# A change to a kernel

A Trainium2 kernel in raw Bass. Each change is traced through the code before it is run; then its result is given, and at the end why.

## The inputs

From the reference program:

~~~python
D_MODEL = 1024
BATCH = 1
SEQ = 256
DEPTH = 2
GRID_W = 64
CTX_LEN = 256
A_HEAD_DIM = 64
A_HEADS = D_MODEL // (2 * A_HEAD_DIM)
A_KV_HEADS = A_HEADS // 4
WINDOW = 128
A_BLOCK = WINDOW
ROPE_BASE = 10000.0
ROPE_AXIS = A_HEAD_DIM // 2
B_DV = 64
B_DK = B_DV // 2
B_HEADS = D_MODEL // (4 * B_DV)
GLA_RANK = 16
GLA_TAU = 16.0
GLA_CHUNK = 16
C_DH = 64
C_HEADS = D_MODEL // (4 * C_DH)
MLSTM_CHUNK = 64
MLSTM_CONV = 3
A_OUT = A_HEADS * A_HEAD_DIM
A_KV = A_KV_HEADS * A_HEAD_DIM
B_KW = B_HEADS * B_DK
B_VW = B_HEADS * B_DV
C_W = C_HEADS * C_DH
MIX_WIDTH = A_OUT + B_VW + C_W
IN_SPLITS = (A_OUT, A_KV, A_KV, B_KW, B_KW, B_VW, B_VW, GLA_RANK, GLA_RANK, C_W, C_W, C_W, 4 * C_HEADS, C_W)
IN_WIDTH = A_OUT + 2 * A_KV + 2 * B_KW + 2 * B_VW + 2 * GLA_RANK + 4 * C_W + 4 * C_HEADS
D_FF = 2816
FFN_RES = 0.5
N_MOD = 9
EPS = 1e-6
kernel_name = 'hybrid_headgroup_diffusion_block'
_drawn_inputs = setup_inputs
def setup_inputs(seed: int = 0) -> dict:
    key = jax.random.key(seed)
    ks = jax.random.split(key, 24)
    def nrm(k, shape, s):
        return jax.random.normal(k, shape, jnp.float32) * s
    n_l = DEPTH
    return {
        'x': nrm(ks[0], (BATCH, SEQ, D_MODEL), 1.0),
        'c': nrm(ks[1], (BATCH, D_MODEL), 1.0),
        'ctx': nrm(ks[2], (BATCH, CTX_LEN, D_MODEL), 1.0),
        'c_ctx': nrm(ks[3], (D_MODEL,), 1.0),
        'ada_w': nrm(ks[4], (n_l, D_MODEL, N_MOD * D_MODEL), D_MODEL ** -0.5),
        'ada_b': nrm(ks[5], (n_l, N_MOD * D_MODEL), 0.02),
        'norm_g': 1.0 + nrm(ks[6], (n_l, 6, D_MODEL), 0.02),
        'ffn1_wg': nrm(ks[7], (n_l, D_MODEL, D_FF), D_MODEL ** -0.5),
        'ffn1_wu': nrm(ks[8], (n_l, D_MODEL, D_FF), D_MODEL ** -0.5),
        'ffn1_wd': nrm(ks[9], (n_l, D_FF, D_MODEL), D_FF ** -0.5),
        'ffn2_wg': nrm(ks[10], (n_l, D_MODEL, D_FF), D_MODEL ** -0.5),
        'ffn2_wu': nrm(ks[11], (n_l, D_MODEL, D_FF), D_MODEL ** -0.5),
        'ffn2_wd': nrm(ks[12], (n_l, D_FF, D_MODEL), D_FF ** -0.5),
        'w_in': nrm(ks[13], (n_l, D_MODEL, IN_WIDTH), D_MODEL ** -0.5),
        'b_in': nrm(ks[14], (n_l, IN_WIDTH), 0.02),
        'w_out': nrm(ks[15], (n_l, MIX_WIDTH, D_MODEL), MIX_WIDTH ** -0.5),
        'attn_sink': nrm(ks[16], (n_l, A_HEADS), 0.5),
        'gla_w_alpha': nrm(ks[17], (n_l, 2, GLA_RANK, B_KW), GLA_RANK ** -0.5),
        'gla_b_alpha': nrm(ks[18], (n_l, 2, B_KW), 0.1),
        'gla_norm': 1.0 + nrm(ks[19], (n_l, B_VW), 0.02),
        'mlstm_conv': nrm(ks[20], (n_l, MLSTM_CONV, 2 * C_W), MLSTM_CONV ** -0.5),
        'mlstm_f_bias': jnp.linspace(3.0, 6.0, C_HEADS, dtype=jnp.float32) + nrm(ks[21], (n_l, 2, C_HEADS), 0.1),
        'mlstm_norm': 1.0 + nrm(ks[22], (n_l, C_W), 0.02),
    }
def setup_inputs(seed=0):
    import zlib
    import numpy as np
    out = dict(_drawn_inputs(seed))
    spreads = {}
    factors = {}
    for name, (base, spread) in spreads.items():
        noise = np.random.default_rng([zlib.crc32(name.encode()), seed]).standard_normal(out[name].shape)
        drawn = base * np.exp(spread * noise) if base else spread * noise
        out[name] = jnp.asarray(drawn.astype(out[name].dtype))
    for name, factor in factors.items():
        out[name] = (out[name] * factor).astype(out[name].dtype)
    return out
~~~

## The kernel

This version passes the check below. Parts that the changes do not touch are left out, as marked.

~~~python
import math
from contextlib import ExitStack
import concourse.bass as bass
from concourse import mybir
ALU = mybir.AluOpType
ACT = mybir.ActivationFunctionType
F32 = mybir.dt.float32
F32R = mybir.dt.float32r
U32 = mybir.dt.uint32
AX_X = mybir.AxisListType.X
P = 128
DM = 1024
KT = DM // P
# ... lines 14 to 36 left out
A_HEADS, A_DIM, A_GROUPS = 8, 64, 2
B_HEADS, B_DK, B_DV = 4, 32, 64
C_HEADS, C_DIM = 4, 64
RANK, TAU = 16, 16.0
FFN_RES = 0.5
# ... lines 42 to 49 left out
T_SMALL, T_GK, T_GQ, T_GV, T_K, T_V, T_Q, T_MQ, T_MK, T_GG, T_OG, T_MV = 0, 1, 2, 3, 5, 6, 7, 11, 13, 15, 17, 19
# ... lines 51 to 57 left out
GATE_ROW = 32
# ... lines 59 to 90 left out
def hybrid_block_kernel(nc, x, c, ctx_in, c_ctx, ada_w, ada_b, norm_g, ffn1_wg, ffn1_wu, ffn1_wd, ffn2_wg, ffn2_wu,
# ... lines 92 to 94 left out
    with ExitStack() as stack:
# ... lines 96 to 112 left out
        H = own("H", [P, KT, TOK])
# ... lines 114 to 125 left out
        tmp_a = [own(f"tmp_a{i}", [P, TOK]) for i in range(2)]
        tmp_b = [own(f"tmp_b{i}", [P, TOK]) for i in range(2)]
        sq_sum = tmp_b[0]
        RSTD_AT = cursor[0]
        rstd = own("rstd", [P, TOK])
        ident = own("ident", [P, P])
        ones = own("ones", [P, 1])
# ... lines 133 to 137 left out
        eps_col = own("eps_col", [P, 1])
# ... lines 139 to 146 left out
        (rows_x, rows_c, *rest) = overlay(HT_AT, HT_SIZE, [
            ("rows_x", [P, TT, DM], F32), ("rows_c", [2 * KT, P], F32),
# ... lines 149 to 151 left out
        (proj, v_tok, vm_tok, y_tok, y_att, rot, cos, sin, band, level_mask, w_alpha, sink, gate_sel, f_bias,
         att_mask, gla_cum, a_col, em_col, row_max, neg_max, row_sum, sink_exp, neg_sink, c_den, ml_s) = overlay(HT_AT, HT_SIZE, [
             ("proj", [P, N_PROJ, TOK], F32), ("v_tok", [P, TT, 3 * P], F32),
             ("vm_tok", [P, TT, C_HEADS, C_DIM + 1], F32), ("y_tok", [P, TT, DM // 2], F32),
# ... lines 156 to 162 left out
        CUM_AT = HT_AT + N_PROJ * sized([P, TOK], F32) + sum(sized(t, F32) for t in (
            [P, TT, 3 * P], [P, TT, C_HEADS, C_DIM + 1], [P, TT, DM // 2], [P, Q_TILES, TOK], [P, P], [P, LAT], [P, LAT], [P, 2, P],
# ... lines 165 to 190 left out
        bank = [stack.enter_context(nc.psum_tensor(f"bank{i}", [P, 512], F32)) for i in range(8)]
# ... lines 192 to 204 left out
        ada_summed, ada_rows, ada_turned, mod_part, mod_done, pick_ready, tables = (
            sem(n) for n in ("ada_summed", "ada_rows", "ada_turned", "mod_part", "mod_done", "pick_ready", "tables"))
        (c_loaded, x_loaded, ones_ready, eps_ready, rows_cleared, rows_loaded, c_silu, c_turned, c_ready, x_turned, x_copied,
         rows_turned, vec_ready, out_turned, out_stored, mix_cleared, mix_loaded) = (
            sem(n) for n in ("c_loaded", "x_loaded", "ones_ready", "eps_ready", "rows_cleared", "rows_loaded", "c_silu",
# ... lines 210 to 218 stand in the diff
               "gla_xk", "gla_xq", "gla_ex", "gla_k", "gla_qs", "gla_mm", "gla_put_act", "gla_put", "gla_cx",
               "gla_cqk", "gla_cmm", "gla_cput", "gla_o", "gla_ln", "gla_sqrt", "conv", "conv_part", "conv_k", "qk_ready", "gate_mm",
               "gate_row", "gate_act", "gate_turned", "gate_col", "kq_done", "xg_ready", "w_ready",
               "p_ready", "num_done", "hid_step", "ml_ln", "ml_sqrt", "y_tok_ready", "yt_turned", "yt_full", "yt_hi", "yt_ready")
        norm = {n: sem(n) for n in NORM}
        gated = {n: sem(n) for n in GATED}
        post = {n: sem(n) for n in POST}
# ... lines 226 to 255 left out
        def products(acc, wh, wl, xh, xl, first, last):
            nc.tensor.matmul(acc, wh, xh, start=first, stop=False)
# ... lines 258 to 277 left out
            return n % 2, n // 2
        ffn_w = {0: (ffn1_wg, ffn1_wu, ffn1_wd), 1: (ffn2_wg, ffn2_wu, ffn2_wd)}
        first_unit = {}
        for n, (kind, layer, _, _) in enumerate(units):
            first_unit.setdefault((kind, layer), n)
        def second_unit(layer, q):
# ... lines 284 to 289 stand in the diff
        OUT_ORDER = (4, 5, 0, 1, 2, 3, 6, 7)
        def groups(T):
            return [(0, 0), (1, 2)] + ([(2, 2)] if T == TOK else [])
        def pair_done(T, h, grp, d):
            if T == TOK:
                return 6 * h + 2 * grp + d + 1
# ... lines 296 to 298 left out
        def _(sp):
            sp.dma_start(rows_c[0:KT, :], c.rearrange("a (k p) -> (a k) p", p=P)).then_inc(c_loaded, 16)
            sp.dma_start(rows_c[KT:2 * KT, :], c_ctx.rearrange("(k p) -> k p", p=P)).then_inc(c_loaded, 16)
            sp.dma_start(ident[:], k_ident).then_inc(c_loaded, 16)
# ... lines 303 to 308 left out
            def gate_up(layer, q):
                n0 = first_unit[f"gu{q}", layer]
                src = [w[layer].rearrange("(k p) f -> p k f", p=P) for w in ffn_w[q][0:2]]
                def body(i):
                    for j in range(2):
                        s, k = (n0 + j) % 2, (n0 + j) // 2 + i
                        wait(sp, lo_ready[s], k)
                        for w in range(2):
                            sp.dma_start(raw[s][:, w * DM:(w + 1) * DM].rearrange("p (k c) -> p k c", k=KT),
# ... lines 318 to 332 left out
            for layer in range(DEPTH):
# ... lines 334 to 337 left out
                for t in range(N_PROJ):
# ... lines 339 to 342 left out
                    half = raw[s][:, t % 2 * DM:(t % 2 + 1) * DM]
# ... lines 344 to 357 left out
                def spread(x):
# ... lines 359 to 361 left out
                    sp.dma_start(g_all[d][:, 0:T], g_rows[row:row + 1, 0:T].to_broadcast([P, T])).then_inc(g_loaded[d], 16)
                att_rows = w_out[layer][0:A_HEADS * A_DIM].rearrange("(g j d) f -> g d j f", g=A_GROUPS, j=Q_TILES)
                other_rows = w_out[layer][A_HEADS * A_DIM:DM].rearrange("(k p) f -> p k f", p=P)
# ... lines 365 to 388 left out
        def _(pool):
# ... lines 390 to 422 left out
            def mixer_constants(layer):
                pool.wait_ge(post["ss_done"], 3 * layer + 1)
# ... lines 425 to 429 left out
                for dst, src in ((rot[:], k_rot), (att_mask[:, 0, P:2 * P], k_band[0]), (att_mask[:, 1, 0:P], k_band[1]), (cos[:], k_cos), (sin[:], k_sin),
# ... lines 431 to 435 left out
                                 (sink[:], attn_sink[layer:layer + 1, :].to_broadcast([P, A_HEADS])),
# ... lines 437 to 439 left out
            def gla(layer):
                m, T = mixer, width(layer, 1)
                cum_f, cum_b = gla_cum[:, 0, 0:T], gla_cum[:, 1, 0:T]
                def exponents(lev):
# ... lines 444 to 449 left out
                    nc.gpsimd.tensor_tensor(xk[:, :, 0, :], f[:, :, 0, half - 1:half].to_broadcast(shape), f[:, :, 0, :],
                                            ALU.subtract).then_inc(m["gla_xk"], 1)
                    nc.gpsimd.tensor_tensor(xk[:, :, 1, :], b[:, :, 1, 0:1].to_broadcast(shape), b[:, :, 1, :],
                                            ALU.subtract).then_inc(m["gla_xk"], 1)
                    wait(pool, m["gla_qs"], lev - 1)
                    nc.gpsimd.tensor_tensor(xq[:, :, 1, :], f[:, :, 1, :], f[:, :, 0, half - 1:half].to_broadcast(shape),
                                            ALU.subtract).then_inc(m["gla_xq"], 1)
                    nc.gpsimd.tensor_tensor(xq[:, :, 0, :], b[:, :, 0, :], b[:, :, 1, 0:1].to_broadcast(shape),
# ... lines 458 to 460 left out
                for lev in range(len(LEVELS)):
# ... lines 462 to 465 left out
                    nc.gpsimd.tensor_tensor(gla_kq[lev % 2][:, 0, 0:T], proj[:, T_GK, 0:T], gla_x[lev % 2][:, 0, 0:T],
                                            ALU.mult).then_inc(m["gla_k"], 1)
            def convolution(layer, T):
# ... lines 469 to 474 left out
                for tap in (1, 0, 2):
                    for j in range(2):
                        w = vec2[layer][:, V_CONV + 4 * tap + j:V_CONV + 4 * tap + j + 1]
                        dst, src = view(qk_conv[:, j, 0:T], T), view(proj[:, T_MQ + j, 0:T], T)
                        if tap == 1:
                            nc.gpsimd.tensor_scalar(dst, src, w, None, ALU.mult).then_inc(m["conv"], 1)
# ... lines 481 to 484 left out
                        nc.gpsimd.tensor_scalar(part, src, w, None, ALU.mult).then_inc(m["conv_part"], 1)
# ... lines 486 to 488 left out
            def shifts(layer, T):
                m, NQ = mixer, T // P
                for x in range(2 * C_HEADS):
# ... lines 492 to 494 left out
                    nc.gpsimd.tensor_tensor(xg[d][:, 0:NQ, :], band[:, 1 - d, :].unsqueeze(1).to_broadcast([P, NQ, P]),
                                            g_all[d][:, 0:T].rearrange("p (a b) -> p a b", b=P), ALU.subtract).then_inc(m["xg_ready"], 1)
            nc.gpsimd.memset(ones[:], 1.0).then_inc(ones_ready, 1)
            nc.gpsimd.memset(silu_c[:], 0.0).then_inc(eps_ready, 1)
            nc.gpsimd.memset(eps_col[:], EPS).then_inc(eps_ready, 1)
# ... lines 500 to 508 left out
            pool.wait_ge(post["ss_done"], 2)
# ... lines 510 to 512 left out
            ada_run(BESIDE[1, 0])
            mixer_constants(1)
            gla(1)
            convolution(1, LAT)
            shifts(1, LAT)
        @block.scalar
# ... lines 519 to 525 stand in the diff
                    act.wait_ge(ada_summed, SET_OF[o] + 1)
                elif summed(o):
                    act.wait_ge(ada_added, pairs_before(o + 1))
                else:
                    slot, n = quarter(o, QUARTERS - 1)
                    act.wait_ge(ada_used[slot], n + 1)
                wait(act, ada_turned, SET_OF[o])
                nc.scalar.activation(ada_row[:], (sum_acc if summed(o) else ada_acc)[:], ACT.Copy).then_inc(ada_rows, 1)
            def norm_in(layer, q, z, T):
                for k in range(KT):
                    if z == 0:
                        act.wait_ge(x_copied, k + 1)
                    else:
                        act.wait_ge(post["h_added"], KT * (z - 1) + k + 1)
                    if k == KT // 2 and z > 0:
                        split_hi(act, second_unit(layer, q))
                    wait(act, norm["sq_used"], KT * z + k - 1)
                    nc.scalar.activation(tmp_a[k % 2][:, 0:T], H[:, k, 0:T], ACT.Square).then_inc(norm["sq_ready"], 1)
                mean_root(T, norm["sq_used"], norm["rms_ready"], KT * z + KT)
# ... lines 545 to 548 left out
                for k in range(KT):
                    act.wait_ge(norm["scaled"], KT * z + k + 1)
                    for st in range(T // LAT):
                        part = tmp_b[k % 2][:, st * LAT:(st + 1) * LAT]
                        ins = nc.scalar.activation(part, part, ACT.Identity, bias=mod[layer][:, 3 * q, k, st:st + 1],
                                                   scale=mod[layer][:, 3 * q + 1, k, st:st + 1])
                    ins.then_inc(norm["moded"], 1)
                    act.wait_ge(norm["moded"], KT * z + k + 1)
                    nc.scalar.activation(u_hi[:, k, 0:T], tmp_b[k % 2][:, 0:T], ACT.Copy).then_inc(norm["uhi_ready"], 1)
            def gate_up(layer, q, g, T):
                n0 = first_unit[f"gu{q}", layer]
                def body(i):
                    if (layer, q) in BESIDE and i >= 2 and i - 2 < SUMMED and last_of_set(BESIDE[layer, q][0] + i - 2):
                        ada_row_out(BESIDE[layer, q][0] + i - 2)
                    for j in range(2):
# ... lines 564 to 568 left out
                        nc.scalar.activation(tmp_a[j][:, 0:T], bank[2 * j][:, 0:T], ACT.Silu).then_inc(gated["silu_ready"], 1)
                        act.wait_ge(gated["prod_ready"], FT * g + f + 1)
                        nc.scalar.activation(ht_hi[:, f, 0:T], tmp_b[j][:, 0:T], ACT.Copy).then_inc(gated["hthi_ready"], 1)
                steps(act, FT // 2, body)
            def post_tile(dst, z, t, b, T):
                if t >= 2:
                    act.wait_ge(post["ysq_added"], (KT - 1) * z + t - 1)
                nc.scalar.activation(tmp_a[b][:, 0:T], bank[4 + b][:, 0:T], ACT.Square).then_inc(post["ysq_ready"], 1)
                nc.scalar.activation(dst[:, t, 0:T], bank[4 + b][:, 0:T], ACT.Copy).then_inc(post["y_ready"], 1)
            def down(layer, q, z, T):
# ... lines 579 to 589 left out
                mean_root(T, post["ss_done"], post["ss_rms"], z + 1)
            def project(layer, m, T):
                n0 = first_unit["in", layer]
                for t in range(N_PROJ):
# ... lines 594 to 597 left out
                    rows = P if t != T_SMALL else GATE_ROW + 4 * C_HEADS
# ... lines 599 to 604 left out
                    nc.scalar.activation(proj[0:rows, t, 0:Tt], bank[t % 2][0:rows, 0:Tt], ACT.Identity,
                                         bias=vec2[layer][0:rows, t:t + 1]).then_inc(m["proj_ready"], 1)
                    gla_after(t, layer, m, T)
            def gla_after(t, layer, m, T):
                lev = t + 1 - FIRST_LEVEL
                if t == 2:
# ... lines 611 to 616 left out
                    nc.scalar.activation(z, z, ACT.Exp, scale=-1.0).then_inc(m["gla_act"], 1)
                    act.wait_ge(m["gate_act"], 1)
                    nc.scalar.activation(g_b[:], g_b[:], ACT.Exp, scale=-1.0).then_inc(m["gate_act"], 1)
                    act.wait_ge(m["gla_act"], 2)
                    nc.scalar.activation(z, z, ACT.Ln, bias=1.0).then_inc(m["gla_act"], 1)
                    act.wait_ge(m["gate_act"], 2)
                    nc.scalar.activation(g_b[:], g_b[:], ACT.Ln, bias=1.0).then_inc(m["gate_act"], 1)
                elif 0 <= lev < len(LEVELS):
                    act.wait_ge(m["gla_xk"], 2 * lev + 2)
                    act.wait_ge(m["gla_xq"], 2 * lev + 2)
                    nc.scalar.activation(gla_x[lev % 2][:, :, 0:T], gla_x[lev % 2][:, :, 0:T], ACT.Exp,
                                         scale=1.0 / TAU).then_inc(m["gla_ex"], 1)
# ... lines 629 to 639 left out
                elif lev == len(LEVELS):
# ... lines 641 to 643 left out
                    for d in range(2):
                        nc.scalar.activation(gla_x[0][:, d, 0:LAT], gla_cum[:, d, 0:LAT], ACT.Exp, scale=1.0 / TAU)\
                            .then_inc(m["gla_cx"], 1)
                        nc.scalar.activation(gla_x[0][:, d, LAT:TOK], gla_cum[:, d, LAT:TOK], ACT.Exp, scale=-1.0 / TAU,
                                             bias=bt_col[:, d:d + 1]).then_inc(m["gla_cx"], 1)
# ... lines 649 to 665 left out
                elif t == ROPE_AT + 2:
# ... lines 667 to 669 left out
                    nc.scalar.activation(em_col[:].rearrange("p a b -> p (a b)"), bank[GATE_BANK][:, TT * 64:2 * TT * 64], ACT.Exp,
                                         scale=-1.0).then_inc(m["gate_col"], 1)
            def mixing(layer, m, T):
# ... lines 673 to 689 left out
                def decays(x):
# ... lines 691 to 697 left out
                    for grp in range(T // LAT):
                        at = 2 * grp
                        for si in range(2):
                            nc.scalar.activation(W[at][:, si, si * P:(si + 1) * P], xg[d][:, 2 * grp + si, :], ACT.Exp,
                                                 bias=a_col[:, 2 * grp + si, r:r + 1])
                        ti = 1 - d
                        nc.scalar.activation(W[at][:, d, ti * P:(ti + 1) * P],
                                             G[:, grp * LAT + ti * P:grp * LAT + (ti + 1) * P], ACT.Exp,
                                             bias=a_col[:, 2 * grp + d, r:r + 1], scale=-1.0)
                    for j in range(2):
                        last = nc.scalar.activation(W[1][:, j, :], G[:, 0:LAT], ACT.Exp,
                                                    bias=a_col[:, 2 + j, r:r + 1], scale=-1.0)
# ... lines 710 to 712 left out
                for i in range(N):
# ... lines 714 to 719 left out
                    for g in range(A_GROUPS):
# ... lines 721 to 723 left out
                        nc.scalar.activation(probs[i % 2][:, g, 0:W], scores, ACT.Exp, bias=neg_max[:, e:e + 1],
                                             scale=A_DIM ** -0.5, accum_out=row_sum[:, e:e + 1]).then_inc(m["exp_done"], 1)
# ... lines 726 to 737 left out
                nc.scalar.activation(ml_s[:, 2, :, 0:NQ], ml_s[:, 1, :, 0:NQ], ACT.Sqrt, bias=eps_col[:], scale=1.0 / 64)\
                    .then_inc(m["ml_sqrt"], 1)
                for f in OUT_ORDER:
# ... lines 741 to 743 left out
                    else:
                        act.wait_ge(m["yt_full"], f - 3)
                        src = tmp_b[f % 2][:, 0:T]
                    nc.scalar.activation(u_hi[:, f, 0:T], src, ACT.Copy).then_inc(m["yt_hi"], 1)
            def head_norm(m, buffers, ln, root, streams):
                ln_s = buffers[2]
                for g in range(streams):
                    act.wait_ge(m[ln], 6 * g + 5)
                    nc.scalar.activation(ln_s[:, 2, 8 * g:8 * g + 8], ln_s[:, 1, 8 * g:8 * g + 8], ACT.Sqrt,
                                         bias=eps_col[:], scale=1.0 / 64).then_inc(m[root], 1)
            def project_out(layer, z, T):
# ... lines 755 to 760 left out
                mean_root(T, post["ss_done"], post["ss_rms"], z + 1)
# ... lines 762 to 767 left out
            for k in range(KT):
                act.wait_ge(x_turned, k + 1)
                nc.scalar.activation(H[:, k, :], bank[k % 4][:], ACT.Copy).then_inc(x_copied, 1)
            def vectors():
                act.wait_ge(rows_turned, 2 * DEPTH)
                for la in range(DEPTH):
                    nc.scalar.activation(vec1[la][:, 0, :], bank[4][:, la * P:la * P + MOD_TILES], ACT.Copy).then_inc(vec_ready, 1)
                    for q in range(3):
                        for kind in (1, 2):
                            at = (3 * q + kind) * KT
                            row = la * P + MOD_TILES + (2 * q + kind - 1) * KT
                            nc.scalar.activation(vec1[la][:, 1, at:at + KT], bank[4][:, row:row + KT], ACT.Copy,
                                                 scale=FFN_RES if kind == 2 and q != 1 else 1.0).then_inc(vec_ready, 1)
# ... lines 781 to 791 left out
                project_out(layer, z + 1, T)
                norm_in(layer, 2, z + 2, T)
                gate_up(layer, 1, 2 * layer + 1, T)
                down(layer, 1, z + 2, T)
            for n, (g, t) in enumerate(((0, 0), (0, 1), (1, 0))):
                act.wait_ge(out_turned, n + 1)
# ... lines 798 to 824 stand in the diff
                low(KT - 1)
            def ada_sums(o, r):
                slot, n = quarter(o, r)
                pair = pairs_before(o)
                at = ADA_SETS[SET_OF[o]].index(o)
# ... lines 830 to 833 left out
                for kk in range(2):
                    for e in range(2):
                        col = SILU_AT + SILU_STEP * (2 * r + kk) + e
                        acc, c_k = ada_sum[4 * (pair % 2) + 2 * (at % 2) + e], silu_c[:, col:col + 1]
                        if r + kk == 0:
                            ins = nc.vector.tensor_scalar(acc[:], ada_slot[slot][:, kk, :], c_k, None, ALU.mult)
                        else:
# ... lines 841 to 847 left out
                            ins = nc.vector.scalar_tensor_tensor(acc[:], ada_slot[slot][:, kk, :], c_k, acc[:], ALU.mult, ALU.add)
                        if kk + e < 2:
                            ins.then_inc(ada_part, 1)
                        else:
                            ins.then_inc(ada_used[slot], 1)
            def gate_up(layer, q, g, T):
                n0 = first_unit[f"gu{q}", layer]
                def body(i):
                    for j in range(2):
# ... lines 857 to 863 left out
                        nc.vector.tensor_tensor(tmp_b[j][:, 0:T], bank[2 * j + 1][:, 0:T], tmp_a[j][:, 0:T],
                                                ALU.mult).then_inc(gated["prod_ready"], 1)
                        dve.wait_ge(gated["hthi_ready"], FT * g + f + 1)
                        nc.vector.tensor_tensor(ht_lo[:, f, 0:T], tmp_b[j][:, 0:T], ht_hi[:, f, 0:T].bitcast(F32),
# ... lines 868 to 875 left out
            def add_squares(z, t, b, T, first):
                if t == KT - 1:
                    return
                dve.wait_ge(post["ysq_ready"], KT * z + t + 1)
                if first:
                    ins = nc.vector.tensor_copy(sq_sum[:, 0:T], tmp_a[b][:, 0:T])
                else:
                    dve.wait_ge(post["ysq_added"], (KT - 1) * z + t)
# ... lines 884 to 894 stand in the diff
                    if k + 1 < KT:
                        scale(k + 1)
                    dve.wait_ge(post["y_scaled"], KT * z + k + 1)
                    for st in range(T // LAT):
                        cols = slice(st * LAT, (st + 1) * LAT)
                        ins = nc.vector.scalar_tensor_tensor(H[:, k, cols], tmp_b[k % 2][:, cols],
                                                             mod[layer][:, 3 * q + 2, k, st:st + 1], H[:, k, cols],
                                                             ALU.mult, ALU.add)
                    ins.then_inc(post["h_added"], 1)
# ... lines 904 to 914 left out
            def mod_tables():
                dve.wait_ge(vec_ready, 8 * DEPTH)
                for la in range(DEPTH):
                    for mm in (1, 4, 7):
                        bias = vec1[la][:, 0, mm * KT:(mm + 1) * KT]
                        nc.vector.tensor_scalar(bias, bias, 1.0, None, ALU.add).then_inc(tables, 1)
# ... lines 921 to 923 left out
            def modulation(o):
                dve.wait_ge(ada_turned, SET_OF[o] + 1)
                for e, other in enumerate(ADA_SETS[SET_OF[o]]):
                    layer, b = ADA_ORDER[other]
                    at = b // 2 * KT + b % 2 * 4
                    bias, gain = (vec1[layer][:, w, at:at + 4].unsqueeze(2).to_broadcast([P, 4, 2]) for w in range(2))
                    this = mod[layer][:, b // 2, b % 2 * 4:b % 2 * 4 + 4, :]
                    new = columns(o)[:, 0:32].rearrange("p (k e) -> p k e", e=8)[:, :, 2 * e:2 * e + 2]
                    nc.vector.tensor_tensor(this, new, bias, ALU.add).then_inc(mod_part, 1)
                    dve.wait_ge(mod_part, other + 1)
                    nc.vector.tensor_tensor(this, this, gain, ALU.mult).then_inc(mod_done, 1)
            def mixing(layer, m, T):
# ... lines 936 to 940 left out
                nc.vector.tensor_scalar(neg_sink[:], sink[:], -1.0, None, ALU.mult).then_inc(m["sink_step"], 1)
# ... lines 942 to 952 left out
                def inverses(qb):
# ... lines 954 to 957 left out
                    nc.vector.reciprocal(row_sum[:, at], row_sum[:, at]).then_inc(m["den_step"], 1)
                def outputs(qb):
                    dve.wait_ge(m["den_ready"], qb + 1)
                    dve.wait_ge(m["pv_done"], Q_TILES * (qb + 1))
                    nc.vector.tensor_tensor(y_att[:, :, qb * P:(qb + 1) * P], bank[PV_BANK][:].rearrange("p (j q) -> p j q", q=P),
                                            den_inv[:].rearrange("p (j q) -> p j q", q=P), ALU.mult).then_inc(m["att_ready"], 1)
                def centred(h):
# ... lines 965 to 967 left out
                    nc.vector.tensor_scalar(ml_s[:, 3, h, 0:NQ], ml_s[:, 0, h, 0:NQ], -1.0 / 64, None, ALU.mult).then_inc(m["ml_ln"], 1)
                    dve.wait_ge(m["ml_ln"], n + 2)
                    nc.vector.tensor_tensor(y, y, ml_s[:, 3, h, 0:NQ].unsqueeze(2).to_broadcast([P, NQ, C_DIM]), ALU.add).then_inc(m["ml_ln"], 1)
                    dve.wait_ge(m["ml_ln"], n + 3)
                    nc.vector.tensor_tensor(ml_sq[:, 0:NQ, :], y, y, ALU.mult).then_inc(m["ml_ln"], 1)
# ... lines 973 to 975 left out
                def heads_done(x):
# ... lines 977 to 981 left out
                    def step(ins):
                        nonlocal n
                        n += 1
                        ins.then_inc(m["hid_step"], 1)
                        dve.wait_ge(m["hid_step"], n)
                    step(nc.vector.scalar_tensor_tensor(c_den[:, 0:NQ], den, -1.0, em_col[:, 0:NQ, 32 * d + h],
                                                        ALU.mult, ALU.max))
# ... lines 989 to 1079 left out
                def gated_out(f):
# ... lines 1081 to 1083 left out
                    nc.vector.scalar_tensor_tensor(tmp_b[f % 2][:, 0:T], bank[TURN_BANKS[f]][:, 0:T], vec2[layer][:, V_GLAN + f - 4:V_GLAN + f - 3],
                                                   proj[:, T_GG + f - 4, 0:T], ALU.mult, ALU.mult).then_inc(m["yt_full"], 1)
# ... lines 1086 to 1095 left out
                nc.vector.reciprocal(ml_s[:, 0, :, 0:NQ], ml_s[:, 2, :, 0:NQ]).then_inc(m["ml_ln"], 1)
                dve.wait_ge(m["ml_ln"], 5 * C_HEADS + 1)
                for tt in range(NQ):
                    ins = nc.vector.tensor_tensor(y_tok[:, tt, 256:512].rearrange("p (h d) -> p h d", d=C_DIM), hid[:, tt, :, :],
                                                  ml_s[:, 0, :, tt].unsqueeze(2).to_broadcast([P, C_HEADS, C_DIM]), ALU.mult)
                    if tt % 2 == 1:
                        ins.then_inc(m["y_tok_ready"], 1)
# ... lines 1103 to 1109 left out
            def rope(layer, m):
# ... lines 1111 to 1113 left out
                for b, t, n in pieces:
                    dve.wait_ge(m["rot_done"], b + 1)
                    shape = [P, n, LAT]
                    nc.vector.tensor_tensor(rope_tmp[:, 2 * b:2 * b + n, :], bank[2 + b][:, 0:n * LAT].rearrange("p (a t) -> p a t", a=n),
                                            sin[:].unsqueeze(1).to_broadcast(shape), ALU.mult).then_inc(m["rope_step"], 1)
                    nc.vector.tensor_tensor(proj[:, t:t + n, 0:LAT], proj[:, t:t + n, 0:LAT],
                                            cos[:].unsqueeze(1).to_broadcast(shape), ALU.mult).then_inc(m["rope_step"], 1)
# ... lines 1121 to 1131 left out
            def gla_after(t, layer, m, T):
                lev = t + 1 - FIRST_LEVEL
                if t == 2:
# ... lines 1135 to 1147 left out
                    for st in range(2):
# ... lines 1149 to 1151 left out
                        nc.vector.tensor_tensor_scan(gla_cum[:, 1, cols][:, ::-1], one, gla_z[:, 1, cols][:, ::-1], 0.0,
                                                     ALU.mult, ALU.add).then_inc(m["gla_cum_ready"], 1)
                    dve.wait_ge(m["gla_cum_ready"], 4)
                    nc.vector.tensor_scalar(bt_col[:, 0:1], gla_cum[:, 0, TOK - 1:TOK], 1.0 / TAU, None, ALU.mult).then_inc(m["gla_bt"], 1)
                    nc.vector.tensor_scalar(bt_col[:, 1:2], gla_cum[:, 1, LAT:LAT + 1], 1.0 / TAU, None, ALU.mult).then_inc(m["gla_bt"], 1)
                elif t == 3:
                    dve.wait_ge(m["proj_ready"], T_GQ + 1)
                    nc.vector.tensor_scalar(proj[:, T_GQ, 0:T], proj[:, T_GQ, 0:T], B_DK ** -0.5, None, ALU.mult).then_inc(m["gla_q"], 1)
                    dve.wait_ge(m["gla_q"], 1)
                elif 0 <= lev < len(LEVELS):
                    dve.wait_ge(m["gla_ex"], lev + 1)
                    wait(dve, m["gla_mm"], B_HEADS * (lev - 1))
                    nc.vector.tensor_tensor(gla_kq[lev % 2][:, 1, 0:T], proj[:, T_GQ, 0:T], gla_x[lev % 2][:, 1, 0:T],
                                            ALU.mult).then_inc(m["gla_qs"], 1)
# ... lines 1166 to 1169 left out
                elif lev == len(LEVELS):
                    dve.wait_ge(m["gla_mm"], B_HEADS * (lev - 1))
                    nc.vector.tensor_scalar(gla_kq[lev % 2][:, 1, 0:T], proj[:, T_GQ, 0:T], 2.0, None, ALU.mult).then_inc(m["gla_qs"], 1)
# ... lines 1173 to 1188 left out
            def keys_convolution(layer, m):
                dve.wait_ge(m["proj_ready"], T_MK + 2)
                dve.wait_ge(m["v_turned"], 2)
                for n, tap in enumerate((1, 0, 2)):
                    wait(dve, m["conv_k"], 2 * n)
                    for j in range(2, 4):
                        w = vec2[layer][:, V_CONV + 4 * tap + j:V_CONV + 4 * tap + j + 1]
                        dst, src = (t.rearrange("p (s t) -> p s t", t=LAT) for t in (qk_conv[:, j, :], proj[:, T_MQ + j, :]))
                        if tap == 1:
                            nc.vector.tensor_scalar(dst, src, w, None, ALU.mult).then_inc(m["conv_k"], 1)
                            continue
                        d, p = (dst[:, :, 1:LAT], src[:, :, 0:LAT - 1]) if tap == 0 else (dst[:, :, 0:LAT - 1], src[:, :, 1:LAT])
                        nc.vector.scalar_tensor_tensor(d, p, w, d, ALU.mult, ALU.add).then_inc(m["conv_k"], 1)
            def gate_rows(m, part_no):
                def scans(out_t, in_t, op0, base):
                    for part in range(2):
                        for d in range(2):
# ... lines 1206 to 1209 left out
                            first = 0.0 if part == 0 else out_t[r, end:end + 1]
# ... lines 1211 to 1213 left out
                            if op0 == ALU.mult:
                                ins = nc.vector.tensor_tensor_scan(o, one, x, first, ALU.mult, ALU.add)
                            else:
                                ins = nc.vector.tensor_tensor_scan(o, x, x, first, ALU.max, ALU.max)
                            ins.then_inc(m["gate_row"], 1)
# ... lines 1219 to 1245 left out
            def head_norm(m, buffers, ln, root, sources, ready, at):
                n = 0
                ln_c, ln_sq, ln_s = buffers
                for g, src in enumerate(sources):
                    if ready is not None:
                        dve.wait_ge(ready, g + 1)
# ... lines 1252 to 1258 left out
                    nc.vector.tensor_scalar(ln_s[:, 3, G], ln_s[:, 0, G], -1.0 / 64, None, ALU.mult).then_inc(m[ln], 1)
# ... lines 1260 to 1262 left out
                    nc.vector.tensor_tensor(ln_sq[:, G, :], ln_c[:, G, :], ln_c[:, G, :], ALU.mult).then_inc(m[ln], 1)
# ... lines 1264 to 1266 left out
                    nc.vector.reciprocal(ln_s[:, 0, G], ln_s[:, 2, G]).then_inc(m[ln], 1)
                    n += 6
                    dve.wait_ge(m[ln], n)
                    for t in range(2):
                        four = slice(8 * g + 4 * t, 8 * g + 4 * t + 4)
                        ins = nc.vector.tensor_tensor(y[:, t], ln_c[:, four, :],
                                                ln_s[:, 0, four].unsqueeze(2).to_broadcast([P, 4, 64]), ALU.mult)
                    ins.then_inc(m["y_tok_ready"], 1)
# ... lines 1275 to 1281 left out
            nc.vector.tensor_reduce(pick[:], ident[:].rearrange("p (j r) -> p r j", j=4)[:, 0:8, :], AX_X, ALU.add).then_inc(pick_ready, 1)
# ... lines 1283 to 1301 left out
        def _(pe):
# ... lines 1303 to 1306 left out
            def ada_quarter(o, r):
# ... lines 1308 to 1310 left out
                rows = 32 if len(members) == 1 else 8
# ... lines 1312 to 1314 left out
                for kk in range(2):
                    k = 2 * r + kk
                    lane, c0 = 32 * (k % 4), SILU_AT + SILU_STEP * k - 2 * at
                    last = nc.tensor.matmul(ada_acc[lane:lane + rows, :], silu_c[:, c0:c0 + rows], ada_slot[slot][:, kk, :],
# ... lines 1319 to 1344 left out
            def turn_block(o):
                members = ADA_SETS[SET_OF[o]]
                n = 2 * len(members)
                pe.wait_ge(ada_rows, SET_OF[o] + 1)
                wait(pe, mod_part, members[0])
                for t in range(4):
# ... lines 1351 to 1361 stand in the diff
                    ada_quarters(half[0], (2 * half[1], 2 * half[1] + 1))
            def gate_up(layer, q, g, z, T):
                n0 = first_unit[f"gu{q}", layer]
                def body(i):
                    for j in range(2):
# ... lines 1367 to 1371 left out
                        first = isinstance(i, int) and i + j == 0
                        turns = [(w, k) for k in range(KT) for w in range(2)] if first else \
                            [(w, k) for w in range(2) for k in range(KT)]
                        for w, k in turns:
                            if first and w == 0:
                                pe.wait_ge(norm["u_ready"], KT * z + k + 1)
                            last = products(bank[2 * j + w][:, 0:T], tile_of(w_hi[s], w * DM, k), tile_of(w_lo[s], w * DM, k),
# ... lines 1379 to 1382 left out
                            if j == 0 and i >= 2 and i - 2 < SUMMED and last_of_set(o - 2):
                                turn_block(o - 2)
                            if j == 1 and i >= 2 and i % 2 == 0 and i <= SUMMED:
                                add_partitions(o - 1)
                        late(layer, q, 2 * i + j)
# ... lines 1388 to 1397 stand in the diff
                def body(i):
                    for t in range(2):
                        wait(pe, post["y_ready"], KT * z + 2 * i + t - 1)
                        for j in range(2):
                            s = begin(n0 + 2 * t + j, i, 2)
# ... lines 1403 to 1414 left out
            def project(layer, m, z, T):
                n0 = first_unit["in", layer]
                def tile(t, k):
                    s = (n0 + t // 2) % 2
                    Tt = T if t in LAT_ONLY else TOK
                    rows = P if t != T_SMALL else GATE_ROW + 4 * C_HEADS
                    at = t % 2 * DM
                    return products(bank[t % 2][0:rows, 0:Tt], tile_of(w_hi[s], at, k)[:, 0:rows],
                                    tile_of(w_lo[s], at, k)[:, 0:rows], u_hi[:, k, 0:Tt], u_lo[:, k, 0:Tt], k == 0, k == KT - 1)
                s = begin(n0)
                for k in range(KT):
                    pe.wait_ge(norm["u_ready"], KT * z + k + 1)
                    first = tile(0, k)
                    last = tile(1, k)
                    if k == KT - 1:
                        first.then_inc(m["tile_done"], 1)
# ... lines 1431 to 1439 left out
            def gla_after(t, layer, m, z, T):
# ... lines 1441 to 1450 left out
                elif t == 5:
                    pe.wait_ge(m["proj_ready"], T_GV + 2)
                    pe.wait_ge(m["gla_z_ready"], 2)
                    for b in range(2):
                        for tt in range(2 * b, 2 * b + 2):
                            for v in range(2):
                                at = (tt % 2 * 2 + v) * P
                                last = nc.tensor.transpose(bank[6 + b][:, at:at + P], proj[:, T_GV + v, tt * P:(tt + 1) * P], ident[:])
# ... lines 1459 to 1523 left out
            def project_out(layer, m, z, T):
                n0 = first_unit["out", layer]
                pe.wait_ge(m["att_ready"], T // P)
                for u in range(KT // 2):
                    s = begin(n0 + u)
                    for t in range(2 * u, 2 * u + 2):
                        wait(pe, post["y_ready"], KT * z + t - 1)
# ... lines 1531 to 1670 left out
            nc.tensor.transpose(bank[0][:, 0:2 * KT], rows_c[:], ident[0:2 * KT, 0:2 * KT]).then_inc(c_turned, 1)
# ... lines 1672 to 1681 left out
            for la in range(DEPTH):
                for v in range(2):
                    at = (2 * v + la) * P
                    nc.tensor.transpose(bank[4][:, at:at + P], rows_v[2 * la + v][:], ident[:]).then_inc(rows_turned, 1)
# ... lines 1686 to 1705 left out
            for g in range(2):
                for cc in range(4):
                    pe.wait_ge(post["h_added"], KT * (3 * DEPTH - 1) + 4 * g + cc + 1)
                    for t in range(LAT // P):
                        ins = nc.tensor.transpose(bank[2 * t + g][:, cc * P:(cc + 1) * P], H[:, 4 * g + cc, t * P:(t + 1) * P], ident[:])
# ... lines 1711 to 1716 left out
def _constants():
    import numpy as np
    ident = np.eye(P, dtype=np.float32)
# ... lines 1720 to 1730 left out
    rows, cols = (tok // 64).astype(np.float32), (tok % 64).astype(np.float32)
# ... lines 1732 to 1764 left out
~~~

## The check

Each version is built for the chip and then run in the instruction-level simulator with its race detector on. The run must end, and the outputs must be finite and agree with the reference within bounds. A version can fail by a data race, a semaphore race, a deadlock, NaN or inf, wrong values, a read of memory that it has not written, or a refusal by the build. The simulator fills memory that was never written with NaN and refuses most reads of bytes that still belong to an earlier tile.

## Change 1, to the kernel above

~~~diff
--- before.py
+++ after.py
@@ -210,9 +210,9 @@
                              "c_turned", "c_ready", "x_turned", "x_copied", "rows_turned", "vec_ready",
                              "out_turned", "out_stored", "mix_cleared", "mix_loaded"))
         out_copied = [sem(f"out_copied{t}") for t in range(2 * LAT // P)]
-        NORM = ("sq_ready", "sq_used", "rms_ready", "rstd_ready", "scaled", "moded", "uhi_ready", "u_ready")
+        NORM = ("sq_ready", "sq_used", "rms_ready", "rstd_ready", "rstd_spread", "scaled", "moded", "uhi_ready", "u_ready")
         GATED = ("silu_ready", "prod_ready", "hthi_ready", "ht_ready")
-        POST = ("y_ready", "ysq_ready", "ysq_added", "ss_done", "ss_rms", "ss_rstd", "y_scaled", "h_added")
+        POST = ("y_ready", "ysq_ready", "ysq_added", "ss_done", "ss_rms", "ss_rstd", "ss_spread", "y_scaled", "h_added")
         MIX = ("proj_ready", "tile_done", "v_turned", "v_ready", "vm_ready", "rot_done", "rope_step", "score", "max_step",
                "exp_done", "turned", "pt_act", "pt_dve", "pv_done", "sink_step", "sink_sum", "sink_done", "den_step",
                "den_turned", "den_ready", "att_ready", "gla_z_mm", "gla_z_ready", "gla_act", "gla_la", "gla_cum_ready", "gla_bt", "gla_q",
@@ -284,6 +284,7 @@
             return first_unit["in" if q == 1 else f"gu{q // 2}", layer] + 1
         def width(layer, part):
             return LAT if layer == DEPTH - 1 and part > 0 else TOK
+        SPREAD_BANK = 5
         S_BANK, T_BANK, PV_BANK, KQ_BANK, NUM_BANK = 0, 2, 4, 5, 7
         GATE_BANK, MV_BANKS = 5, (7, 4)
         TURN_BANKS = {4: 5, 5: 6, 6: 7, 7: 5}
@@ -519,7 +520,8 @@
         def _(act):
             def mean_root(T, need, ready, need_count):
                 act.wait_ge(need, need_count)
-                nc.scalar.activation(rstd[:, 0:T], bank[7][:, 0:T], ACT.Sqrt, bias=eps_col[:], scale=1.0 / DM)\
+                rows = 32 * T // P
+                nc.scalar.activation(rstd[0:rows, 0:P], bank[7][0:rows, 0:P], ACT.Sqrt, bias=eps_col[0:rows], scale=1.0 / DM)\
                     .then_inc(ready, 1)
             def ada_row_out(o):
                 if o < FIRST_BLOCKS:
@@ -798,27 +800,28 @@
                 nc.scalar.activation(Y_ffn[:, 2 * t + g, :], bank[2 * t + g][:], ACT.Copy).then_inc(out_copied[2 * t + g], 1)
         @block.vector
         def _(dve):
-            def invert(need, need_count, ready, ready_count, T):
+            def invert(need, need_count, ready, T):
                 dve.wait_ge(need, need_count)
-                nc.vector.reciprocal(rstd[:, 0:T], rstd[:, 0:T]).then_inc(ready, 1)
-                dve.wait_ge(ready, ready_count)
+                rows = 32 * T // P
+                nc.vector.reciprocal(rstd[0:rows, 0:P], rstd[0:rows, 0:P]).then_inc(ready, 1)
             def norm_in(layer, q, z, T):
                 if z > 0:
                     split_lo(dve, second_unit(layer, q))
-                invert(norm["rms_ready"], z + 1, norm["rstd_ready"], z + 1, T)
+                invert(norm["rms_ready"], z + 1, norm["rstd_ready"], T)
                 if z == 0:
                     mod_tables()
                     split_lo(dve, 0)
                     for o in range(FIRST_BLOCKS):
                         modulation(o)
                 dve.wait_ge(mod_done, MODS_BEFORE[z])
+                dve.wait_ge(norm["rstd_spread"], z + 1)
                 def low(k):
                     dve.wait_ge(norm["uhi_ready"], KT * z + k + 1)
                     nc.vector.tensor_tensor(u_lo[:, k, 0:T], tmp_b[k % 2][:, 0:T], u_hi[:, k, 0:T].bitcast(F32),
                                             ALU.subtract).then_inc(norm["u_ready"], 1)
                 for k in range(KT):
                     wait(dve, norm["u_ready"], KT * z + k - 1)
-                    nc.vector.tensor_tensor(tmp_b[k % 2][:, 0:T], H[:, k, 0:T], rstd[:, 0:T], ALU.mult)\
+                    nc.vector.tensor_tensor(tmp_b[k % 2][:, 0:T], H[:, k, 0:T], bank[SPREAD_BANK][:, 0:T], ALU.mult)\
                         .then_inc(norm["scaled"], 1)
                     if k >= 1:
                         low(k - 1)
@@ -884,11 +887,12 @@
                     ins = nc.vector.tensor_tensor(sq_sum[:, 0:T], sq_sum[:, 0:T], tmp_a[b][:, 0:T], ALU.add)
                 ins.then_inc(post["ysq_added"], 1)
             def post_norm(layer, q, z, T, Y):
-                invert(post["ss_rms"], z + 1, post["ss_rstd"], z + 1, T)
+                invert(post["ss_rms"], z + 1, post["ss_rstd"], T)
                 dve.wait_ge(mod_done, MODS_BEFORE_POST[z])
+                dve.wait_ge(post["ss_spread"], z + 1)
                 def scale(k):
                     wait(dve, post["h_added"], KT * z + k - 1)
-                    nc.vector.tensor_tensor(tmp_b[k % 2][:, 0:T], Y[:, k, 0:T], rstd[:, 0:T], ALU.mult)\
+                    nc.vector.tensor_tensor(tmp_b[k % 2][:, 0:T], Y[:, k, 0:T], bank[SPREAD_BANK][:, 0:T], ALU.mult)\
                         .then_inc(post["y_scaled"], 1)
                 scale(0)
                 for k in range(KT):
@@ -1351,11 +1355,22 @@
                     last = nc.tensor.matmul(columns(o)[:, 8 * t:8 * t + n], ada_row[:, t * P:(t + 1) * P], pick[:, 0:n],
                                             start=True, stop=True)
                 last.then_inc(ada_turned, 1)
+            def token_sums(squares, T, first, last):
+                for g in range(T // P):
+                    ins = nc.tensor.matmul(bank[7][32 * g:32 * g + 32, 0:P], ones[:].to_broadcast([P, 32]), squares[:, g * P:(g + 1) * P],
+                                           start=first, stop=last)
+                return ins
+            def spread_rows(T):
+                for g in range(T // P):
+                    ins = nc.tensor.matmul(bank[SPREAD_BANK][:, g * P:(g + 1) * P], ident[0:32 * T // P, 32 * g:32 * g + 1].to_broadcast([32 * T // P, P]),
+                                           rstd[0:32 * T // P, 0:P], start=True, stop=True)
+                return ins
             def norm_in(z, T):
                 for k in range(KT):
                     pe.wait_ge(norm["sq_ready"], KT * z + k + 1)
-                    nc.tensor.matmul(bank[7][:, 0:T], ones[:].to_broadcast([P, P]), tmp_a[k % 2][:, 0:T], start=(k == 0), stop=(k == KT - 1))\
-                        .then_inc(norm["sq_used"], 1)
+                    token_sums(tmp_a[k % 2], T, k == 0, k == KT - 1).then_inc(norm["sq_used"], 1)
+                pe.wait_ge(norm["rstd_ready"], z + 1)
+                spread_rows(T).then_inc(norm["rstd_spread"], 1)
             def late(layer, q, unit):
                 half = late_half(layer, q, unit)
                 if half is not None:
@@ -1388,10 +1403,11 @@
                 steps(pe, FT // 2, body)
             def sum_squares(z, T):
                 pe.wait_ge(post["ysq_added"], (KT - 1) * (z + 1))
-                nc.tensor.matmul(bank[7][:, 0:T], ones[:].to_broadcast([P, P]), sq_sum[:, 0:T], start=True, stop=False)
+                token_sums(sq_sum, T, True, False)
                 pe.wait_ge(post["ysq_ready"], KT * z + KT)
-                nc.tensor.matmul(bank[7][:, 0:T], ones[:].to_broadcast([P, P]), tmp_a[(KT - 1) % 2][:, 0:T], start=False, stop=True)\
-                    .then_inc(post["ss_done"], 1)
+                token_sums(tmp_a[(KT - 1) % 2], T, False, True).then_inc(post["ss_done"], 1)
+                pe.wait_ge(post["ss_rstd"], z + 1)
+                spread_rows(T).then_inc(post["ss_spread"], 1)
             def down(layer, q, g, z, T):
                 n0 = first_unit[f"dn{q}", layer]
                 half = FT // 2
~~~

### Trace

1. The diff, hunk by hunk.
   - Two semaphores are added, `rstd_spread` in `NORM` and `ss_spread` in `POST`.
   - `SPREAD_BANK = 5` is added.
   - ACT `mean_root` reads `bank[7][0:rows, 0:P]` and writes `rstd[0:rows, 0:P]`, rows = 32·T/128.
   - DVE `invert` works on that region, and loses its own wait and `ready_count`.
   - DVE `norm_in` and `post_norm` wait for the spread semaphores and multiply by `bank[5][:, 0:T]` instead of `rstd`.
   - PE gains `token_sums` (bank 7, one 32-partition strip per 128 tokens) and `spread_rows` (reads `ident` and `rstd`, writes bank 5). `norm_in` gains both.
   - PE `sum_squares` uses both as well.

2. Arithmetic of the sums. T = 512: g = 0..3, outputs at partitions 0, 32, 64, 96, each [32, 128]. The stationary operand is `ones` seen as [128, 32], the moving one `squares[:, 128g:128g+128]`. Row 32g+r, column n holds the sum over 128 partitions for token 128g+n. T = 256: g = 0, 1, rows 0..63. rows = 32·512/128 = 128 and 32·256/128 = 64, so the root reads exactly what was written. A 32-column output at partition 96 is also what `ada_acc[lane:lane + rows, :]` does with lane 96.

3. Do four open groups in bank 7 clear each other? For k = 0 each g has `start=True`, for k = 1..7 none does. The Trainium skill (PSUM) says that the zero region is the bank times the quadrants written, and that groups in different quadrants are independent. Each g owns one quadrant. After k = 7 each strip holds eight additions. In `sum_squares` the first call has start True and the second False, with the same strips. No partial sum is lost.

4. Arithmetic of the spread. The stationary operand is `ident[0:rows, 32g:32g+1]` broadcast to [rows, 128], one in row 32g. The moving operand is `rstd[0:rows, 0:128]`. The output at every partition m and column n is rstd[32g, n], the value for token 128g+n, put at column 128g+n. g = 3 gives columns 384..511, inside one 2 KiB bank. All rows multiplied by zero were just written by the root and are finite, so no stale NaN enters. With T = 256 only rows 0..63 are read. Each `start=True` clears bits over bank 5, but each group is one matmul with disjoint columns, so nothing adds afterwards. The values are correct.

5. Operands. `rstd` and `ident` are F32 in SBUF, and matmul output is PSUM. The DVE `tensor_tensor` takes H or Y from SBUF and one input from PSUM; the skill's PSUM page forbids two PSUM inputs only. `eps_col[0:rows]` is [rows, 1], matching the rows. `ident` is loaded before the earlier transpose of `rows_c` by PE itself. Two semaphores more than the passing version; the total cannot be formed from the printed lines.

6. The removed same-engine wait. Previously DVE waited for its reciprocal before reading `rstd`. Now the chain is reciprocal → `rstd_ready` → `pe.wait_ge(norm["rstd_ready"], z + 1)` → `spread_rows` → `rstd_spread` → `dve.wait_ge(norm["rstd_spread"], z + 1)` → read of bank 5. Each has one increment per z: first 1, at z = 5 it is 6. The last matmul carries the increment; matmuls complete in program order. The post chain is the same with `ss_rstd` and `ss_spread`. Ordered.

7. Can the new PE waits close a cycle? `norm_in`, z = 0: PE waits for `rstd_ready` 1. That needs the DVE `invert`, which needs `rms_ready` from ACT, which needs `sq_used` 8, all from matmuls before the wait. `mod_tables`, which needs `vec_ready` from ACT behind PE's `rows_turned`, and `modulation`, which needs PE's `ada_turned`, stand after `invert`. With z > 0 DVE first does `split_lo` for the second unit, which needs `split_hi` by ACT at k = 4, before `mean_root`; raw weights come from SP into slots already released. `sum_squares`: PE waits for `ss_rstd`, which needs `ss_rms`, from `ss_done` just issued. `dve.wait_ge(mod_done, ...)` stands after the reciprocal. No cycle on the printed lines.

8. Bank 5 against the post tiles. `post_tile` reads `bank[4 + b]`; tile 7 has b = 1, bank 5. `sum_squares` waits for `ysq_ready`, which only covers the Square, while the Copy of tile 7 also reads bank 5. Can the spread overwrite it before the Copy? PE waits for `ss_rstd`, from the DVE reciprocal, from `ss_rms` on the ACT root, issued behind the Copy on ACT. The skill calls ScalarE's queue strict FIFO, and the kernel attaches one increment to the last of several activations in `decays`. The Copy is finished before that root completes.

9. Bank 5, readers in `post_norm`. The scale calls k = 0..7 read it. The next writer is `spread_rows` in the following `norm_in`, behind `rstd_ready` z+1, whose reciprocal follows all eight scale calls on DVE. Meanwhile PE only writes bank 7 there. Bank 7 itself is rewritten after `sq_ready`, whose Square awaited `h_added`, behind `ss_rms`; the ACT read is over.

10. Bank 5, readers in `norm_in`. `gate_up` writes banks 0..3; its first tile waits `u_ready` 8z+8, which follows the last scale. Later work beside it is behind that in PE order. `project` takes banks 0 and 1, and its first two tiles also run through `u_ready` for k = 7, so `GATE_BANK` and `TURN_BANKS` uses come later. In `project_out`, bank 5's former readers of the mixer precede the post tiles as before.

11. z = 0 is the remaining place. Between `invert` and the scale calls DVE runs `modulation(o)` for the first blocks, so PE may issue conditioning matmuls after its spread. `vectors` uses bank 4. The banks of `ada_acc`, `sum_acc` and `columns(o)` are in left-out lines, and so is the PE order there. If one of them is bank 5, the spread is overwritten or collides; no printed line shows that.

12. The `rstd` buffer. Anything overlaid at `RSTD_AT` waited on events behind the old reads; PE's read ends before the spread semaphore, hence before the first scale. The next root on `rstd` follows `sq_used` or `ss_done` from later PE work. Live range is shorter at the end.

13. Weighing. The arithmetic, accumulation groups, semaphore chains and waits close. The riskiest new access is the spread into bank 5 behind ACT's Copy of tile 7, closed by `pe.wait_ge(post["ss_rstd"], z + 1)` through the ACT root. The residue is the unseen bank choice at z = 0. The forecast is a pass.

Verdict before the run: it passes the check (chance of passing: 77 in 100).

### Result

The version passed the check. It also gave the right result on a Trainium2 chip.

## Why change 1 passed

A near version failed with a data race:

~~~text
PsumBankConflict: PSUM bank conflict (core 0): PE WRITE(bank5) and the earlier PE WRITE(bank5) both use PSUM bank 5, partitions 0-31, and nothing orders them: the earlier instruction is PE instruction #66 and engine PE is only synchronized with PE instructions through #65. PSUM collision: two Tensor Engine matmuls from different row tiles (stationary operands at SBUF partitions 0 and 32, tiling mode 32x128) write the same PSUM bank quadrant (partitions 0-127 and 0-127) without ordering. The PE array runs different row tiles of one tiling mode concurrently; on trn2 this is NRT error 1004 (PSUM_COLLISION) at 4 or more fp32 columns per matmul and silently wrong sums at 1-2 columns.
[cut]
~~~

From that version to this one:

~~~diff
--- before.py
+++ after.py
@@ -1363,6 +1363,6 @@
             def spread_rows(T):
                 for g in range(T // P):
-                    ins = nc.tensor.matmul(bank[SPREAD_BANK][:, g * P:(g + 1) * P], ones[32 * g:32 * g + 1].to_broadcast([1, P]),
-                                           rstd[32 * g:32 * g + 1, 0:P], start=True, stop=True)
+                    ins = nc.tensor.matmul(bank[SPREAD_BANK][:, g * P:(g + 1) * P], ident[0:32 * T // P, 32 * g:32 * g + 1].to_broadcast([32 * T // P, P]),
+                                           rstd[0:32 * T // P, 0:P], start=True, stop=True)
                 return ins
             def norm_in(z, T):
~~~

The riskiest place is `spread_rows`: up to four back-to-back matmuls write bank 5, each over all 128 partitions, with no wait between them. Queue order on the Tensor Engine is enough for that, in one tiling mode, only when they share a row tile. The Trainium skill's PSUM page says that different row tiles may not access one bank at the same time.

Here every operand starts at SBUF partition 0: `ident[0:32 * T // P, 32 * g:32 * g + 1]` and `rstd[0:32 * T // P, 0:P]`. The contraction spans 128 rows at T = 512 and 64 at T = 256. The index g moves only the column of `ident`, so row 32g is picked by the single 1 in that column, and the other rows contribute zero times a finite value.

The near version picked the row by its start partition, with `ones[32 * g:32 * g + 1]` and `rstd[32 * g:32 * g + 1, 0:P]`. Its message names stationary operands at partitions 0 and 32, mode 32x128, both writing bank 5. That is g = 0 against g = 1. Disjoint columns did not help, because the conflict goes by bank and quadrant.

`token_sums` is a different case: it contracts all 128 partitions, and its outputs lie in separate quadrants of bank 7, four at T = 512 and two at T = 256.

The trace in hindsight. The forecast was right, but the deciding risk was never tested. Step 4 comes nearest: it works out the [rows, 128] stationary operand and "one in row 32g", yet it checks only arithmetic, disjoint columns and `has_written` bits. It never asks which row tile each of the four writes to bank 5 uses. Step 3 treats quadrants for bank 7 only. Step 8 leans on `decays`, whose increment stands in left-out lines, and step 11 leaves the bank choice at z = 0 to left-out lines. The simulator pass shows no conflict reported there, and the chip gave the right result.

To carry over. When consecutive matmuls write one PSUM bank and quadrant with no wait or explicit drain between them, compare the start partitions and row counts of their SBUF operands: different row tiles of one tiling mode collide even when the output columns are disjoint.
